# A change to a kernel

A Trainium2 kernel in raw Bass. Each change is traced through the code before it is run; then its result is given, and at the end why.

## The inputs

From the reference program:

~~~python
D_MODEL = 1024
BATCH = 1
SEQ = 256
DEPTH = 2
GRID_W = 64
CTX_LEN = 256
D_MIX = D_MODEL
GROUP_W = D_MIX // 4
GLA_HEADS = 4
GLA_DV = GROUP_W // GLA_HEADS
GLA_DK = GLA_DV // 2
GLA_QK_W = GLA_HEADS * GLA_DK
GLA_GATE_RANK = 16
GLA_GATE_NORM = 16.0
GLA_CHUNK = 64
CONF_WIDTH = 31
SC_WIDTH = 3
POOL_WINDOWS = (2, 4, 8, 16)
POOL_GROUPS = 4
POOL_GW = GROUP_W // POOL_GROUPS
N_GROUPS = 4
EXPERTS_PER_GROUP = 8
N_EXPERTS = N_GROUPS * EXPERTS_PER_GROUP
TOP_K_INNER = 2
D_EXPERT = D_MODEL // 2
MOE_BLOCK = 256
NORM_EPS = 1e-6
IN_SPLITS = (GLA_QK_W, GLA_QK_W, GROUP_W, GROUP_W, GLA_GATE_RANK, GLA_GATE_RANK,
             2 * GROUP_W, GROUP_W, GROUP_W, GROUP_W, GROUP_W)
N_IN = 2 * GLA_QK_W + 2 * GLA_GATE_RANK + 8 * GROUP_W
kernel_name = 'hybrid_parallel_group_flow_block'
_drawn_inputs = setup_inputs
def setup_inputs(seed: int = 0) -> dict:
    key = jax.random.key(seed)
    keys = iter(jax.random.split(key, 32))
    def rnd(shape, scale):
        return jax.random.normal(next(keys), shape, jnp.float32) * scale
    L, D = DEPTH, D_MODEL
    return {
        'x': rnd((BATCH, SEQ, D), 1.0),
        'c': rnd((BATCH, D), 1.0),
        'ctx': rnd((BATCH, CTX_LEN, D), 1.0),
        'c_ctx': rnd((D,), 1.0),
        'w_mod': rnd((L, D, 6 * D), 0.5 * D ** -0.5),
        'b_mod': rnd((L, 6 * D), 0.02),
        'g_norm1': 1.0 + rnd((L, D), 0.05),
        'g_norm2': 1.0 + rnd((L, D), 0.05),
        'w_in': rnd((L, D, N_IN), D ** -0.5),
        'gla_w_gate_f': rnd((L, GLA_GATE_RANK, GLA_QK_W), GLA_GATE_RANK ** -0.5),
        'gla_b_gate_f': rnd((L, GLA_QK_W), 0.1),
        'gla_w_gate_b': rnd((L, GLA_GATE_RANK, GLA_QK_W), GLA_GATE_RANK ** -0.5),
        'gla_b_gate_b': rnd((L, GLA_QK_W), 0.1),
        'gla_g_out': 1.0 + rnd((L, GROUP_W), 0.05),
        'conf_w_dw': rnd((L, CONF_WIDTH, GROUP_W), CONF_WIDTH ** -0.5),
        'conf_b_dw': rnd((L, GROUP_W), 0.02),
        'conf_ln_g': 1.0 + rnd((L, GROUP_W), 0.05),
        'conf_ln_b': rnd((L, GROUP_W), 0.02),
        'sc_w_dw': rnd((L, SC_WIDTH, GROUP_W), SC_WIDTH ** -0.5),
        'pool_w': rnd((L, POOL_GROUPS, POOL_GW, POOL_GW), POOL_GW ** -0.5),
        'pool_scale': 1.0 + rnd((L, GROUP_W), 0.1),
        'w_out': rnd((L, D_MIX, D), D_MIX ** -0.5),
        'router_w_group': rnd((L, D, N_GROUPS), D ** -0.5),
        'router_b_group': rnd((L, N_GROUPS), 0.01),
        'router_w_expert': rnd((L, D, N_EXPERTS), D ** -0.5),
        'router_b_expert': rnd((L, N_EXPERTS), 0.01),
        'expert_w_in': rnd((L, N_EXPERTS, D, 2 * D_EXPERT), D ** -0.5),
        'expert_w_out': rnd((L, N_EXPERTS, D_EXPERT, D), D_EXPERT ** -0.5),
        'g_final': 1.0 + rnd((D,), 0.05),
    }
def setup_inputs(seed=0):
    import zlib
    import numpy as np
    out = dict(_drawn_inputs(seed))
    spreads = {}
    factors = {'c_ctx': 2.983,
     'gla_w_gate_f': 2.752,
     'gla_b_gate_f': 5.475,
     'gla_w_gate_b': 3.403,
     'gla_b_gate_b': 8.0,
     'gla_g_out': 5.184,
     'conf_b_dw': 5.134,
     'conf_ln_g': 5.796,
     'conf_ln_b': 21.34,
     'router_b_group': 14.404,
     'router_b_expert': 21.91,
     'pool_scale': 3.177}
    for name, (base, spread) in spreads.items():
        noise = np.random.default_rng([zlib.crc32(name.encode()), seed]).standard_normal(out[name].shape)
        drawn = base * np.exp(spread * noise) if base else spread * noise
        out[name] = jnp.asarray(drawn.astype(out[name].dtype))
    for name, factor in factors.items():
        out[name] = (out[name] * factor).astype(out[name].dtype)
    return out
~~~

## The kernel

This version passes the check below. Parts that the changes do not touch are left out, as marked.

~~~python
import numpy as np
from contextlib import ExitStack
import concourse.bass as bass
from concourse import mybir
ALU = mybir.AluOpType
ACT = mybir.ActivationFunctionType
F32 = mybir.dt.float32
BF16 = mybir.dt.bfloat16
I32 = mybir.dt.int32
U32 = mybir.dt.uint32
AX_X = mybir.AxisListType.X
P = 128
D = 1024
KT = D // P
DEPTH = 2
# ... lines 16 to 18 left out
TILES = (SEQ + CTX) // P
GRID_W = 64
ROWS = SEQ // GRID_W
# ... lines 22 to 26 left out
RANK = 16
# ... lines 28 to 34 left out
NG = 4
EPG = 8
NE = NG * EPG
# ... lines 38 to 41 left out
AHEAD = BUFS - 1
BLK = 64
HALF = D // 2
# ... lines 45 to 50 left out
PADW = 8
PX = GRID_W + 2 * PADW
POOL_X = ROWS * PX
# ... lines 54 to 57 left out
def _const_layout():
    at = 0
# ... lines 60 to 93 left out
        nt = layer_tiles(l)
# ... lines 95 to 113 left out
def psum_jobs(l):
    nt = layer_tiles(l)
    jobs = [(("mod", 0), "A"), (("mod", 1), "A"), (("modT", 0), "D"), (("mod", 2), "A"), (("mod", 3), "A"),
            (("modT", 1), "D"), (("vec",), "D")]
    jobs += [(("norm", 0, k), "AD"[k % 2]) for k in range(KT)]
    jobs += [(("cgate", 0), "A"), (("ca", 0), "D"), (("cgate", 1), "A"), (("ca", 1), "D")]
# ... lines 120 to 136 stand in the diff
            jobs += [(("ty", t - 1), "A")]
    jobs += [(("ty", nt - 1), "A")]
# ... lines 139 to 147 stand in the diff
        self.keys = [k for k, _ in jobs]
        self.readers = [c for _, c in jobs]
        self.at = {k: i for i, k in enumerate(self.keys)}
# ... lines 151 to 173 left out
def build(nc, t_in, out):
    ctx = ExitStack()
    with ctx:
# ... lines 177 to 183 left out
        gates = sb("gates", [P, 2, D])
# ... lines 185 to 187 left out
        zT = sb("zT", [P, TILES * P])
# ... lines 189 to 196 left out
        wrt = sb("wrt", [P, KT, NE + NG])
        rbias = sb("rbias", [P, 1])
# ... lines 199 to 201 left out
        msb = sb("msb", [P, 2, 512])
# ... lines 203 to 215 left out
        hd = nc.dram_tensor("h_rows", [2 * TILES * P, HALF], F32, kind="Internal").ap()
        gd = nc.dram_tensor("gate_rows", [2 * 2 * DEPTH, D], F32, kind="Internal").ap()
        yd = nc.dram_tensor("y_rows", [2 * 2 * TILES * P, HALF], F32, kind="Internal").ap()
# ... lines 219 to 224 left out
        def bc(ap, axis, n):
            v = ap.unsqueeze(axis)
            shape = list(v.shape)
            shape[axis] = n
            return v.broadcast_to(shape)
        ident = const("ident")
        ones = const("ones")
        slot = [ring[:, s * SLOT:(s + 1) * SLOT] for s in range(6)]
        aT = actT[:, :].rearrange("p (k t) -> p k t", k=KT)
# ... lines 234 to 237 left out
        sg = conv[:, 0:1024].rearrange("p (m t) -> p m t", m=2)
        glu = conv[:, 1024:2048].rearrange("p (m t) -> p m t", m=2)
# ... lines 240 to 255 left out
        htok = states[:, 0:4096].rearrange("p (t d) -> p t d", t=TILES)
        oneh = work[:, 4096:6144].bitcast(BF16).rearrange("p (n s) -> p n s", s=512)
        iota = work[:, 2048:2560]
# ... lines 259 to 270 left out
        yin = states[:, 0:4096].rearrange("p (b j d) -> p b j d", b=2, j=2)
# ... lines 272 to 290 left out
        pos = sm(2 * TILES).rearrange("p (j t) -> p j t", j=2)
        cnt = sm(9)
# ... lines 293 to 296 left out
        lgT = work[:, 3328:3840]
        made, read_a, read_d = sem("made"), sem("read_a"), sem("read_d")
# ... lines 299 to 303 left out
        s_mpar = sem("modulation_params_loaded")
        s_par = sem("params_loaded")
        s_gs = sem("gate_rows_stored")
        s_gb = sem("gates_loaded")
        s_dve, s_act, s_pool = sem("vector_step"), sem("scalar_step"), sem("pool_step")
        s_setup = sem("pool_zeroed")
# ... lines 310 to 317 left out
        s_u = sem("conf_u_ready")
        s_sq = sem("conf_squared")
# ... lines 320 to 328 left out
        s_hd = sem("h_rows_stored")
        s_M = sem("choices_ready")
        s_oneh = sem("positions_onehot")
# ... lines 332 to 340 left out
        x_idx, x_gath, x_t1, x_xeT, x_g1, x_raw, x_t2, x_sil, x_hT, x_g2, x_y, x_scat = [
            [sem(f"x_{n}{l}") for l in range(DEPTH)] for n in x_names]
        s_w1 = sem("first_output_weighted")
        s_yin = [sem("y_loaded0"), sem("y_loaded1")]
# ... lines 345 to 350 left out
        jobs = PsumJobs([j for l in range(DEPTH) for j in psum_jobs(l)])
        chunks = Ring()
        for l in range(DEPTH):
            for n, key in enumerate(stream(l)):
                chunks.add(key, n % 4)
# ... lines 356 to 362 stand in the diff
            eng.wait_ge(made, i + 1)
            return PS[i % 8]
        def done(ins, who, l, *key):
            i = jobs.at[(l,) + key]
            jobs.taken[who].append(i)
            assert jobs.taken[who] == sorted(jobs.taken[who]) and jobs.upto[i][who] == len(jobs.taken[who]), key
            return ins.then_inc(read_a if who == "A" else read_d, 1)
        def got(eng, who, l, *key):
            eng.wait_ge(read_a if who == "A" else read_d, jobs.upto[jobs.at[(l,) + key]][who])
# ... lines 372 to 380 left out
        def yin_loads(l, t):
            b = t % 2
            return sum((LAYER_T[q] - b + 1) // 2 for q in range(l)) + t // 2 + 1
# ... lines 384 to 390 stand in the diff
        WIN = [(C_CONF, C_SC), (C_SC, C_XP), (C_XP, N_IN), (C_Q, C_G), (C_G, C_CONF)]
        ewin = t_in["expert_w_in"].rearrange("l e (p h k) n -> (l e) h p (k n)", h=2, k=4)
# ... lines 393 to 406 left out
        def route(dve, link, tt, ts, stt, shift_scale, l, nt):
            N = nt * P
# ... lines 409 to 411 left out
            bank = take(dve, l, "routerT")
# ... lines 413 to 422 stand in the diff
            rev4, rev32 = bc(const("rev4"), 1, nt), bc(const("rev32"), 1, nt)
# ... lines 424 to 441 left out
                    link(stt(lm, oh, -4.0 * BIG, lm, ALU.mult, ALU.add))
# ... lines 443 to 449 stand in the diff
                tt(rhs[j][:, 0:nt, NE:], oh, bc(hi[:, j, :], 2, NE), ALU.mult)
            bank = take(dve, l, "pos")
# ... lines 452 to 456 left out
            red(pos[:, 0, 0:nt], t1, ALU.add)
            link(red(pos[:, 1, 0:nt], t2, ALU.add))
# ... lines 459 to 466 stand in the diff
            done(ins, "D", l, "cnt")
            got(dve, "D", l, "cnt")
            red(cnt[0:NE, 8:9], cnt[0:NE, 1:8], ALU.add).then_inc(s_nb, 1)
# ... lines 470 to 491 left out
            dve.memset(stab[:, :, NE:], 2000000)
# ... lines 493 to 498 stand in the diff
        def _(sp):
            sp.dma_start(craw[:, 0, :], t_in["c"][0].rearrange("(p k) -> p k", k=KT)).then_inc(s_c, 16)
            sp.dma_start(craw[:, 1, :], t_in["c_ctx"].rearrange("(p k) -> p k", k=KT)).then_inc(s_c, 16)
            for l in range(DEPTH):
                for local, key in enumerate(stream(l)):
                    s, _ = chunks.where[key]
                    n = key[2]
                    if local >= 2:
                        sp.wait_ge(slot_ready[chunks.where[stream(l)[local - 2]][0]],
# ... lines 508 to 514 stand in the diff
                        sp.wait_ge(expert_free, NE * l - (s < 3))
                    if key[1] == "mod":
                        src = wmod[l][:, :, n * 512:(n + 1) * 512]
                    elif key[1] == "win":
                        src = win[l][:, :, WIN[n][0]:WIN[n][1]]
                    else:
                        src = wout[l][:, 4 * (1 - n):4 * (1 - n) + 4, :]
                    sp.dma_start(slot_view(key), src).then_inc(slot_ready[s], 16)
                for e in range(2):
                    for c in range(3):
                        s = 3 * e + c
                        if s < 4:
                            key = [k for k in stream(l) if chunks.where[k][0] == s][-1]
                            sp.wait_ge(made, jobs.at[last_use(key)] + 1)
                        else:
                            sp.wait_ge(made, jobs.at[(l, "out", LAYER_T[l] - 1, 1)] + 1)
                        src = ewout[NE * l + e] if c == 2 else ewin[NE * l + e, c]
                        sp.dma_start(slot[s], src).then_inc(slot_ready[s], 16)
                with sp.Fori(1, NE // 2) as pair:
                    e0 = pair * 2
                    for par in range(2):
                        sp.wait_ge(expert_free, e0 + (NE * l + par - 1))
                        sp.sem_inc(s_paced, 1)
                        for c in range(3):
# ... lines 539 to 545 left out
                            if c == 2:
                                src = ewout[bass.ds(e0 + (NE * l + par), 1), :, :].rearrange("o p n -> (o p) n")
                            else:
                                src = ewin[bass.ds(e0 + (NE * l + par), 1), c, :, :].rearrange("o p n -> (o p) n")
                            sp.dma_start(slot[3 * par + c], src).then_inc(slot_ready[3 * par + c], 16)
            for t in range(XT_TILES):
                sp.wait_ge(s_fin, t + 1)
                sp.dma_start(out[0, t * P:(t + 1) * P, :], X[:, t, :]).then_inc(s_out, 16)
            sp.wait_ge(s_out, 16 * XT_TILES)
        @block.gpsimd
        def _(pool):
# ... lines 557 to 561 left out
            pool.memset(csil[:, :, :], 0.0).then_inc(s_setup, 1)
            pool.memset(poolw[:, :, :], 0.0).then_inc(s_setup, 1)
            pool.memset(wgate[:, :], 0.0).then_inc(s_setup, 1)
            pool.memset(zT[:, :], 1.0).then_inc(s_setup, 1)
            for b in range(BUFS):
                pool.dma_start(spare[:, b:b + 1], t_in["c"][0, P * b:P * (b + 1)].rearrange("(p o) -> p o", o=1)) \
                    .then_inc(m_scat[b], 16)
# ... lines 569 to 584 stand in the diff
                pool.memset(S0, 0.0).then_inc(s_setup, 1)
                n = POOL_N if nt == TILES else POOL_X
                for m in range(2):
                    got(pool, "A", l, "pool", m)
                    a, b, src = pA, pB, pin[:, m, :]
# ... lines 590 to 595 left out
                    for q in range(2 if nt == TILES else 1):
                        for h, s in ((0, a), (1, b)):
# ... lines 598 to 601 left out
                                return z[ph, 0:POOL_X].rearrange("p (r w) -> p r w", r=ROWS)[:, :, PADW:PADW + GRID_W]
# ... lines 603 to 609 stand in the diff
                            pool.wait_ge(made, jobs.at[(l, "score", t - 1, d)] + 1)
                        got(pool, "A", l, "tq", d)
# ... lines 612 to 628 stand in the diff
                def gather(buf, e, value):
# ... lines 630 to 636 left out
                def gather_x(b, k, e):
                    at = (b + 1) * (NE + AHEAD) + e
                    pool.tensor_copy(gidx_x[:, :], row_g[:, bass.ds(at, 1)]).then_inc(x_idx[l], 1)
                    pool.tensor_copy(sidx_x[:, :], row_s[:, bass.ds(at, 1)]).then_inc(x_idx[l], 1)
# ... lines 641 to 655 left out
                row_g = gtab[:, :, :].rearrange("p b e -> p (b e)")
# ... lines 657 to 662 stand in the diff
                        pool.wait_ge(m_t1, e0 + (m0 + i + 1))
# ... lines 664 to 683 left out
                    pool.wait_ge(m_scat[i], 16 * ((NE // BUFS) * (l + 1) + 1))
# ... lines 685 to 694 stand in the diff
            def link(ins):
# ... lines 696 to 698 left out
            def copy(o, i, func=ACT.Copy, **kw):
                return act.activation(o, i, func, **kw)
            def load_params(l):
                n = 0
                def ld(o, i):
                    nonlocal n
                    act.dma_start(o, i).then_inc(s_par, 16)
                    n += 1
                b = t_in["b_mod"][l].rearrange("(i p k) -> p i k", p=P, k=KT)
                act.dma_start(bmod[:, :, :], b).then_inc(s_mpar, 16)
                for i in range(2):
                    src = t_in[f"g_norm{i + 1}"][l].rearrange("(p k) -> p k", k=KT)
                    act.dma_start(gnorm[:, i, :], src).then_inc(s_mpar, 16)
                row = lambda name: t_in[name][l:l + 1, :]
                ld(vecs[0:CONF_K, :], t_in["conf_w_dw"][l])
                ld(vecs[V_CB:V_CB + 1, :], row("conf_b_dw"))
                ld(vecs[V_LG:V_LG + 1, :], row("conf_ln_g"))
                ld(vecs[V_LB:V_LB + 1, :], row("conf_ln_b"))
                ld(vecs[V_SC:V_SC + SC_K, :], t_in["sc_w_dw"][l])
                ld(vecs[V_PS:V_PS + 1, :], row("pool_scale"))
                ld(wgate[0:RANK, 0:QK_W], t_in["gla_w_gate_f"][l])
                ld(wgate[RANK:2 * RANK, QK_W:2 * QK_W], t_in["gla_w_gate_b"][l])
                ld(wgate[2 * RANK:2 * RANK + 1, 0:QK_W], row("gla_b_gate_f"))
                ld(wgate[2 * RANK:2 * RANK + 1, QK_W:2 * QK_W], row("gla_b_gate_b"))
                ld(gout[:, :], row("gla_g_out").broadcast_to([P, GROUP_W]))
                for g in range(4):
                    h = 64 * (g % 2)
# ... lines 726 to 742 stand in the diff
                elif l and t < LAYER_T[l - 1]:
                    act.wait_ge(s_comb, sum(LAYER_T[:l - 1]) + t + 1)
                link(act.activation(xn[:, t, :], X[:, t, :], ACT.Square, accum_out=ss[:, t:t + 1]))
# ... lines 746 to 754 stand in the diff
                        root_of_squares(l, n, t)
                    if t >= 1 and l < DEPTH:
# ... lines 757 to 765 stand in the diff
                    for v in range(2 if tiles == TILES else 1):
                        ins = act.activation(aT[:, k, 256 * v:256 * v + 256], bank[:, 256 * v:256 * v + 256],
# ... lines 768 to 770 left out
            for l in range(DEPTH):
                nt = LAYER_T[l]
# ... lines 773 to 784 stand in the diff
                    bank = take(act, l, "cgate", m)
                    done(copy(sg[:, m, 0:N], bank[:, 0:N], ACT.Sigmoid), "A", l, "cgate", m)
# ... lines 787 to 792 left out
                act.wait_ge(s_setup, 4 + 2 * (l + 1))
                for m in range(2):
# ... lines 795 to 797 left out
                    if nt == TILES:
# ... lines 799 to 805 stand in the diff
                    ins = copy(o, bank[:, :].rearrange("p (t d c) -> p t d c", t=2, d=2), ACT.Abs)
                    done(ins, "A", l, "zw", i)
                got(act, "A", l, "zw", 1)
# ... lines 809 to 819 stand in the diff
                    bank = take(act, l, "cum", i)
# ... lines 821 to 847 left out
                for t in range(nt):
# ... lines 849 to 853 left out
                    if t >= 2:
                        act.wait_ge(s_y, sum(LAYER_T[:l]) + t - 1)
# ... lines 856 to 858 left out
                    copy(so, so, ACT.Sqrt, bias=const("eps"), scale=1.0 / DV).then_inc(s_ro, 1)
# ... lines 860 to 863 left out
# ... lines 864 to 886 stand in the diff
                    act.wait_ge(made_sem, value)
                    copy(r, bank[:, :]).then_inc(up, 1)
                def silu(bank, s, made_sem, value, up):
                    act.wait_ge(made_sem, value)
                    copy(s, bank[:, :].rearrange("p (k n) -> p k n", k=4)[:, :, 0:BLK], ACT.Silu).then_inc(up, 1)
# ... lines 892 to 908 left out
        def _(pe):
            mm = pe.matmul
            tr = pe.transpose
            freed = {"A": 0, "D": 0}
            def open_(l, *key):
                i = jobs.at[(l,) + key]
                assert i == jobs.next, (key, jobs.keys[jobs.next])
                jobs.next += 1
                if i >= 8:
                    for c in jobs.readers[i - 8]:
                        if jobs.upto[i - 8][c] > freed[c]:
                            freed[c] = jobs.upto[i - 8][c]
                            pe.wait_ge(read_a if c == "A" else read_d, freed[c])
                return PS[i % 8]
# ... lines 923 to 934 left out
            def mod_T(l, i):
                got(pe, "A", l, "mod", 2 * i + 1)
                bank = open_(l, "modT", i)
                for h in range(2):
                    rows = msb[:, h, :].rearrange("p (q k) -> p k q", k=KT)
                    for k in range(KT):
                        ins = mm(bank[64 * h:64 * h + 64, 2 * k:2 * k + 2], rows[:, k, :], const("sel"),
                                 start=True, stop=True)
                ins.then_inc(made, 1)
# ... lines 944 to 951 left out
            for l in range(DEPTH):
                nt = LAYER_T[l]
                N = nt * P
# ... lines 955 to 969 left out
                def channels(w, m, *key):
# ... lines 971 to 974 left out
                    return ins.then_inc(made, 1)
# ... lines 976 to 987 left out
# ... lines 988 to 994 stand in the diff
                    bank = open_(l, "zw", i)
                    for t in range(2):
                        a = (2 * i + t) * P
# ... lines 998 to 1014 stand in the diff
                    ins = mm(bank[:, 0:N], ones, sg[:, m, 0:N], start=m == 0, stop=m == 1)
                ins.then_inc(made, 1)
                got(pe, "D", l, "zw", 1)
                for i, name in enumerate(("cum_f", "after", "cum_b", "prev")):
                    bank = open_(l, "cum", i)
                    mm(bank[:, :], const(name), la[:, i // 2, :, :].rearrange("p t c -> p (t c)"), start=True,
                       stop=True).then_inc(made, 1)
# ... lines 1022 to 1026 left out
                ins.then_inc(made, 1)
                w = chunk(l, "win", 3)
                for t in range(TILES):
# ... lines 1030 to 1038 left out
                    for m in range(2):
                        bank = open_(l, "pm", m)
                        rows = pin[:, m, 0:POOL_X].rearrange("p (r w) -> p r w", r=ROWS)[:, :, PADW:PADW + GRID_W]
# ... lines 1042 to 1048 left out
                for d in range(2):
# ... lines 1050 to 1052 left out
                    for name, j in (("tq", 0), ("tk", 1)):
# ... lines 1054 to 1056 left out
                        ins.then_inc(made, 1)
                for t in (2, 3, 0, 1):
                    for par in range(2):
# ... lines 1060 to 1064 left out
                        ins.then_inc(made, 1)
                got(pe, "A", l, "tk", 1)
                n_y = sum(LAYER_T[:l])
                def rows_T(t):
                    pe.wait_ge(s_y, n_y + t + 1)
                    bank = open_(l, "ty", t)
# ... lines 1071 to 1082 stand in the diff
                        pe.wait_ge(s_S, l + 1)
                    bank = open_(l, "o", t)
# ... lines 1085 to 1095 left out
                    ins.then_inc(made, 1)
# ... lines 1097 to 1104 left out
                for t in range(nt):
                    got(pe, "A", l, "ty", t)
                    for h in range(2):
# ... lines 1108 to 1112 left out
                        ins.then_inc(made, 1)
                norm_T(l, 1, nt)
                got(pe, "A", l, "norm", 1, KT - 2)
# ... lines 1116 to 1122 stand in the diff
                for t in range(nt):
                    ins = tr(bank[:, t * (NE + NG):(t + 1) * (NE + NG)], lgT[0:NE + NG, t * P:(t + 1) * P],
                             ident[0:NE + NG, 0:NE + NG])
                ins.then_inc(made, 1)
                for t in range(nt):
                    for h in range(2):
                        bank = open_(l, "htok", t, h)
                        for k in range(4):
                            ins = tr(bank[:, k * P:(k + 1) * P], aT[:, 4 * h + k, t * P:(t + 1) * P], ident)
# ... lines 1132 to 1138 stand in the diff
                for t in range(nt):
# ... lines 1140 to 1142 left out
                ins.then_inc(made, 1)
                bank = open_(l, "cnt")
# ... lines 1145 to 1164 stand in the diff
                got(pe, "D", l, "extra")
# ... lines 1166 to 1231 left out
        def _(dve):
# ... lines 1233 to 1242 left out
            def invert_rms(l, n, t):
                dve.wait_ge(s_ss, norm_base(l, n) + t + 1)
                dve.reciprocal(rstd[:, t:t + 1], rstd[:, t:t + 1]).then_inc(s_rstd, 1)
            def combine(l, t):
                dve.wait_ge(s_w1, sum(LAYER_T[:l]) + t + 1)
                if t == 0:
                    dve.wait_ge(s_gb, 16 * GATE_LOADS[l, 5])
                y1, y2 = yin[:, t % 2, 0, :], yin[:, t % 2, 1, :]
                link(stt(y1, y2, wt[:, 1, t:t + 1], y1, ALU.mult, ALU.add))
                link(tt(y1, y1, gates[:, t // XT_TILES, :], ALU.mult))
                tt(X[:, t, :], X[:, t, :], y1, ALU.add).then_inc(s_comb, 1)
            def shift_scale(l, i):
                n, what = (0, i) if i < 2 else (1, i - 3)
                bank = take(dve, l, "modT", i)
                m = bank[:, 0:2 * KT].rearrange("p (k v) -> p v k", v=2)
                b = bc(bmod[:, i, :], 1, 2)
                if i in (2, 5):
                    done(tt(gvec[:, i // 5, :, :], m, b, ALU.add), "D", l, "modT", i)
                    return
                if what == 0:
                    done(tt(modv[:, n, 0, :, :], m, b, ALU.add), "D", l, "modT", i)
                else:
                    ins = tt(mt, m, b, ALU.add)
                    done(ins, "D", l, "modT", i)
                    got(dve, "D", l, "modT", i)
                    stt(modv[:, n, 1, :, :], mt, 1.0, bc(gnorm[:, n, :], 1, 2), ALU.add,
                        ALU.mult).then_inc(s_modv, 1)
# ... lines 1270 to 1315 left out
            for l in range(DEPTH):
                nt = LAYER_T[l]
# ... lines 1318 to 1337 stand in the diff
                    bank = take(dve, l, "ca", m)
# ... lines 1339 to 1346 left out
                dve.sem_inc(s_u, 1)
# ... lines 1348 to 1404 left out
                def masked(t):
                    for d in range(2):
                        bank = take(dve, l, "score", t, d)
                        mask = bc(const("cum_b" if d else "cum_f"), 1, HEADS)
                        ins = tt(scm[:, d, :].rearrange("p (h i) -> p h i", h=HEADS),
                                 bank[:, :].rearrange("p (h i) -> p h i", h=HEADS), mask, ALU.mult)
                        done(ins, "D", l, "score", t, d)
                masked(0)
                for n in range(1, NCH):
                    for d in range(2):
                        c, p = ORDER[d][n], ORDER[d][n - 1]
                        v = step(stt(S[:, d, c, :], S[:, d, p, :], dec[:, d, c:c + 1], S[:, d, c, :], ALU.mult, ALU.add))
# ... lines 1417 to 1431 stand in the diff
                    dve.tensor_reduce(so, sq, AX_X, ALU.add).then_inc(s_so, 1)
# ... lines 1433 to 1441 left out
                dve.wait_ge(s_gb, 16 * GATE_LOADS[l, 2])
# ... lines 1443 to 1517 left out
~~~

## The check

Each version is built for the chip and then run in the instruction-level simulator with its race detector on. The run must end, and the outputs must be finite and agree with the reference within bounds. A version can fail by a data race, a semaphore race, a deadlock, NaN or inf, wrong values, a read of memory that it has not written, or a refusal by the build. The simulator fills memory that was never written with NaN and refuses most reads of bytes that still belong to an earlier tile.

## Change 1, to the kernel above

~~~diff
--- before.py
+++ after.py
@@ -120,17 +120,19 @@
     jobs += [(("scb", 0), "A"), (("scb", 1), "A"), (("scc", 0), "A"), (("scc", 1), "A")]
     jobs += [(("scx", 0), "D"), (("scx", 1), "D"), (("pool", 0), "A"), (("pool", 1), "A")]
     jobs += [(("z",), "A")]
-    jobs += [(("zw", 0), "AD"), (("zw", 1), "AD")]
+    jobs += [(("zw", 0), "AD"), (("zw", 1), "AD"), (("mean",), "D")]
     jobs += [(("g", t), "A") for t in range(nt)]
-    jobs += [(("mean",), "D"), (("var",), "A")]
+    jobs += [(("var",), "A")]
     jobs += [(("cum", i), "A") for i in range(4)] + [(("dec",), "A")]
     jobs += [(("qkv", 0), "A"), (("pm", 0), "D"), (("pm", 1), "D")]
     jobs += [(("qkv", t), "A") for t in range(1, TILES)]
     jobs += [(("mod", 4), "A"), (("mod", 5), "A")]
     jobs += [(("tq", 0), "A"), (("tk", 0), "A"), (("modT", 2), "D"), (("tq", 1), "A"), (("tk", 1), "A")]
     jobs += [(("kv", t, par), "D") for t in (2, 3, 0, 1) for par in range(2)]
+    jobs += [(("score", 0, 0), "D"), (("score", 0, 1), "D")]
     for t in range(nt):
-        jobs += [(("score", t, 0), "D"), (("score", t, 1), "D")]
+        if t + 1 < nt:
+            jobs += [(("score", t + 1, 0), "D"), (("score", t + 1, 1), "D")]
         jobs += [(k, "A" if k[0] == "mod" else "D") for k in fillers(l).get(t, [])]
         jobs += [(("o", t), "AD")]
         if t:
@@ -139,9 +141,9 @@
     jobs += [(("out", t, h), "D") for t in range(nt) for h in range(2)]
     jobs += [(("norm", 1, k), "AD"[k % 2]) for k in range(KT)]
     jobs += [(("router",), "A"), (("routerT",), "D")]
-    jobs += [(("htok", t, h), "AD"[h]) for t in range(nt) for h in range(2)]
-    jobs += [(("mod", 10), "A"), (("mod", 11), "A"), (("modT", 5), "D")]
-    jobs += [(("pos",), "D"), (("cnt",), "D"), (("slots",), "D"), (("extra",), "D")]
+    jobs += [(("htok", t, h), "A") for t in range(nt) for h in range(2)]
+    jobs += [(("mod", 10), "A"), (("mod", 11), "A")]
+    jobs += [(("pos",), "D"), (("cnt",), "D"), (("slots",), "D"), (("extra",), "D"), (("modT", 5), "D")]
     return [((l,) + k, c) for k, c in jobs]
 class PsumJobs:
     def __init__(self, jobs):
@@ -356,7 +358,7 @@
             for e in range(NE):
                 for c in range(3):
                     chunks.add((l, "expert", e, c), 3 * (e % 2) + c)
-        N_PAR = 19
+        N_PAR = 21
         LAYER_T = [layer_tiles(l) for l in range(DEPTH)]
         def take(eng, l, *key):
             i = jobs.at[(l,) + key]
@@ -384,7 +386,7 @@
         GATE_LOADS = {}
         for l in range(DEPTH):
             for i in (2, 5):
-                GATE_LOADS[l, i] = max(GATE_LOADS.values(), default=0) + (2 if l < DEPTH - 1 else 1)
+                GATE_LOADS[l, i] = len(GATE_LOADS) + 1
         wmod = [t_in["w_mod"][l].rearrange("(p k) n -> p k n", k=KT) for l in range(DEPTH)]
         win = [t_in["w_in"][l].rearrange("(p k) n -> p k n", k=KT) for l in range(DEPTH)]
         wout = [t_in["w_out"][l].rearrange("(k p) n -> p k n", p=P) for l in range(DEPTH)]
@@ -413,10 +415,6 @@
             ins = dve.tensor_copy(big_t(logit), bank[:, 0:nt * (NE + NG)].rearrange("p (t n) -> p t n", t=nt))
             done(ins, "D", l, "routerT")
             got(dve, "D", l, "routerT")
-            for t in range(nt):
-                bank = take(dve, l, "htok", t, 1)
-                ins = dve.tensor_copy(htok[:, t, HALF:D], bank[:, :])
-                done(ins, "D", l, "htok", t, 1)
             lg, le = big_t(logit)[:, :, NE:], big_t(logit)[:, :, 0:NE]
             gm, cm, dv, e2, den, pg, v1, v2 = [small_t(z) for z in rr]
             d4, e4, c4, o4 = [big_t(z) for z in r4]
@@ -443,7 +441,6 @@
             tt(M, oh1, oh2, ALU.add).then_inc(s_M, 1)
             ins = tt(dv, v2, v1, ALU.subtract)
             ins.then_inc(s_ddh, 1)
-            shift_scale(l, 5)
             hi = const(f"hi{l}").rearrange("p (j t) -> p j t", j=2)
             for j, oh in enumerate((oh1, oh2)):
                 ts(rhs[j][:, 0:nt, 0:NE], oh, const("tok1"), None, ALU.mult)
@@ -459,8 +456,8 @@
             dve.wait_ge(s_iota, l + 1)
             for j in range(2):
                 for t in range(nt):
-                    ins = ts(oneh[:, j * nt + t, 0:N], iota[:, 0:N], pos[:, j, t:t + 1], None, ALU.is_equal)
-            ins.then_inc(s_oneh, 1)
+                    ts(oneh[:, j * nt + t, 0:N], iota[:, 0:N], pos[:, j, t:t + 1], None,
+                       ALU.is_equal).then_inc(s_oneh, 1)
             bank = take(dve, l, "cnt")
             link(dve.tensor_copy(cnt[0:NE, 0:1], bank[0:NE, 0:1]))
             ins = ts(cnt[0:NE, 1:8], const("thr", NE)[:, 0:7], bank[0:NE, 0:1], None, ALU.is_lt)
@@ -493,6 +490,7 @@
             bank = take(dve, l, "extra")
             ins = dve.tensor_copy(xtab[0:1, :], bank[0:1, 0:2 * NE])
             done(ins, "D", l, "extra")
+            shift_scale(l, 5)
         GATHERS = [len(range(b, NE + AHEAD, BUFS)) for b in range(BUFS)]
         block = ctx.enter_context(nc.Block())
         @block.sync
@@ -508,7 +506,7 @@
                                    chunks.where[stream(l)[local - 2]][1])
                     if l and local == 4:
                         for b in range(2):
-                            sp.wait_ge(s_yin[b], 32 * yin_loads(l - 1, LAYER_T[l - 1] - 2 + b))
+                            sp.wait_ge(s_yin[b], 16 * yin_loads(l - 1, LAYER_T[l - 1] - 2 + b))
                     if local >= 4:
                         sp.wait_ge(made, jobs.at[last_use(stream(l)[local - 4])] + 1)
                     elif l:
@@ -569,16 +567,17 @@
             for l in range(DEPTH):
                 nt = LAYER_T[l]
                 vs = 2 if l < DEPTH - 1 else 1
-                def load_gates(i):
+                def store_gates(i):
                     g = i // 5
                     got(pool, "D", l, "modT", i)
                     row = 2 * (2 * l + g)
                     pool.dma_start(gd[row:row + 2, :].rearrange("v (p k) -> p v k", k=KT),
                                    gvec[:, g, :, :]).then_inc(s_gs, 16)
+                def load_gates(i):
+                    g = i // 5
                     pool.wait_ge(s_gs, 16 * (2 * l + g + 1))
-                    for v in range(vs):
-                        pool.dma_start(gates[:, v, :], gd[row + v:row + v + 1, :].broadcast_to([P, D])) \
-                            .then_inc(s_gb, 16)
+                    row = 2 * (2 * l + g)
+                    pool.dma_start(gates[:, 0:vs, :], bc(gd[row:row + vs, :], 0, P)).then_inc(s_gb, 16)
                 if l:
                     pool.wait_ge(s_comb, sum(LAYER_T[:l]))
                 pool.memset(pin[:, :, :], 0.0).then_inc(s_setup, 1)
@@ -603,7 +602,6 @@
                             link(pool.tensor_tensor(mid(s), mid(s), mid(inv), ALU.mult))
                             link(pool.tensor_tensor(mid(src), mid(s), mid(src), ALU.subtract))
                     pool.sem_inc(s_pdiff, 1)
-                load_gates(2)
                 for t in range(nt):
                     for d in range(2):
                         if t:
@@ -612,17 +610,20 @@
                         pool.tensor_tensor(qbd[:, d, :].rearrange("p (h i) -> p h i", h=HEADS),
                                            bc(qdT[:, d, t * P:(t + 1) * P], 1, HEADS), bc(const("heads"), 2, P),
                                            ALU.mult).then_inc(s_qbd, 1)
+                    if t == 0:
+                        store_gates(2)
+                load_gates(2)
                 pool.wait_ge(made, jobs.at[(l, "router")] + 1)
                 pool.iota(iota, pattern=[[1, 512]], base=0, channel_multiplier=0,
                           allow_small_or_imprecise_dtypes=True).then_inc(s_iota, 1)
                 pool.wait_ge(s_res, sum(LAYER_T[:l + 1]))
-                load_gates(5)
-                got(pool, "D", l, "extra")
+                pool.wait_ge(made, jobs.at[(l, "slots")] + 1)
                 pool.memset(xg[:, :, :], 0.0).then_inc(s_pool, 1)
                 pool.memset(xg_x, 0.0).then_inc(s_pool, 1)
                 steps[0] += 2
                 pool.wait_ge(s_pool, steps[0])
-                pool.wait_ge(s_hd, 16 * sum(LAYER_T[:l + 1]))
+                got(pool, "D", l, "extra")
+                pool.wait_ge(s_hd, 16 * (l + 1))
                 rows_h = hd[0:2 * nt * P, :]
                 rows_y = yd[0:4 * nt * P, :]
                 m0 = (NE + 1) * l
@@ -657,6 +658,8 @@
                 row_s = stab[:, :, :].rearrange("p b e -> p (b e)")
                 for e in range(AHEAD):
                     gather(e, e, (NE + AHEAD) * l + e + 1)
+                store_gates(5)
+                load_gates(5)
                 with pool.Fori(0, NE // BUFS) as turn:
                     e0 = turn * BUFS
                     for i in range(BUFS):
@@ -685,10 +688,8 @@
                 for t in range(nt):
                     if t >= 2:
                         pool.wait_ge(s_comb, sum(LAYER_T[:l]) + t - 1)
-                    for j in range(2):
-                        a = 2 * P * (j * nt + t)
-                        src = yd[a:a + 2 * P, :].rearrange("(p h) n -> p (h n)", h=2)
-                        pool.dma_start(yin[:, t % 2, j, :], src).then_inc(s_yin[t % 2], 16)
+                    src = yd[0:4 * nt * P, :].rearrange("(j t p h) n -> t p j (h n)", j=2, t=nt, h=2)[t]
+                    pool.dma_start(yin[:, t % 2, :, :], src).then_inc(s_yin[t % 2], 16)
         @block.scalar
         def _(act):
             steps = [0]
@@ -726,17 +727,22 @@
                     ld(poolw[h:h + 64, g // 2, h:h + 64], t_in["pool_w"][l, g])
                 ld(wre[:, :, :], t_in["router_w_expert"][l].rearrange("(p k) n -> p k n", k=KT))
                 ld(wrg[:, :, :], t_in["router_w_group"][l].rearrange("(p k) n -> p k n", k=KT))
-                ld(rbias[0:NE, :], t_in["router_b_expert"][l:l + 1, :].rearrange("o n -> n o"))
-                ld(rbias[NE:NE + NG, :], t_in["router_b_group"][l:l + 1, :].rearrange("o n -> n o"))
+                for g in (0, 64):
+                    ld(rbias[g:g + NE, :], t_in["router_b_expert"][l:l + 1, :].rearrange("o n -> n o"))
+                    ld(rbias[g + NE:g + NE + NG, :], t_in["router_b_group"][l:l + 1, :].rearrange("o n -> n o"))
                 assert n == N_PAR, n
             act.dma_start(cst[:, :], t_in["consts"]).then_inc(s_cst, 16)
             act.dma_start(X[:, 0:XT_TILES, :], t_in["x"][0].rearrange("(t p) d -> p t d", p=P)).then_inc(s_in, 16)
             act.dma_start(X[:, XT_TILES:, :], t_in["ctx"][0].rearrange("(t p) d -> p t d", p=P)).then_inc(s_in, 16)
-            act.wait_ge(s_setup, 4)
-            load_params(0)
+            act.wait_ge(s_setup, 1)
             act.wait_ge(s_c, 32)
             for v in range(2):
                 act.activation(csil[:, :, v], craw[:, v, :], ACT.Silu).then_inc(s_csil, 1)
+            act.wait_ge(s_setup, 4)
+            load_params(0)
+            def mod_rows(l, n):
+                bank = take(act, l, "mod", n)
+                done(copy(msb[:, n % 2, :], bank[:, :]), "A", l, "mod", n)
             def root_of_squares(l, n, t):
                 if n == 1:
                     act.wait_ge(s_res, sum(LAYER_T[:l]) + t + 1)
@@ -746,9 +752,12 @@
                 copy(rstd[:, t:t + 1], ss[:, t:t + 1], ACT.Sqrt, bias=const("eps"), scale=1.0 / D).then_inc(s_ss, 1)
             def norm(l, n, tiles):
                 outputs = LAYER_T[l - 1] if l and n == 0 else 0
+                if outputs and l < DEPTH:
+                    mod_rows(l, 0)
+                    mod_rows(l, 1)
                 for t in range(-1 if outputs else 0, tiles + 1):
                     if t + 1 < outputs:
-                        act.wait_ge(s_yin[(t + 1) % 2], 32 * yin_loads(l - 1, t + 1))
+                        act.wait_ge(s_yin[(t + 1) % 2], 16 * yin_loads(l - 1, t + 1))
                         y1 = yin[:, (t + 1) % 2, 0, :]
                         copy(y1, y1, scale=wt[:, 0, t + 1:t + 2]).then_inc(s_w1, 1)
                     if 0 <= t < tiles:
@@ -757,9 +766,9 @@
                         act.wait_ge(s_rstd, norm_base(l, n) + t)
                         act.activation(xn[:, t - 1, :], X[:, t - 1, :], ACT.Copy,
                                        scale=rstd[:, t - 1:t]).then_inc(s_xn, 1)
-            def mod_rows(l, n):
-                bank = take(act, l, "mod", n)
-                done(copy(msb[:, n % 2, :], bank[:, :]), "A", l, "mod", n)
+                    if outputs and l < DEPTH and t == 1:
+                        mod_rows(l, 2)
+                        mod_rows(l, 3)
             def modulate(l, n, tiles):
                 for k in range(0, KT, 2):
                     bank = take(act, l, "norm", n, k)
@@ -773,12 +782,13 @@
                 N = nt * P
                 vs = 2 if l < DEPTH - 1 else 1
                 n_y = sum(LAYER_T[:l])
-                for n in range(4):
-                    mod_rows(l, n)
                 if l == 0:
                     act.wait_ge(s_cst, 16)
                     act.wait_ge(s_in, 32)
                 norm(l, 0, TILES)
+                if l == 0:
+                    for n in range(4):
+                        mod_rows(l, n)
                 act.wait_ge(s_modv, 2 * l + 1)
                 modulate(l, 0, TILES)
                 for m in range(2):
@@ -799,7 +809,9 @@
                         ins = copy(pin[:, m, POOL_X + PADW:POOL_X + PADW + CTX], bank[:, SEQ:SEQ + CTX])
                     done(ins, "A", l, "pool", m)
                 bank = take(act, l, "z")
-                done(copy(zT[0:2 * RANK, :], bank[0:2 * RANK, :]), "A", l, "z")
+                for t in range(TILES):
+                    ins = copy(zT[0:2 * RANK, t * P:(t + 1) * P], bank[2 * RANK * t:2 * RANK * (t + 1), 0:P])
+                done(ins, "A", l, "z")
                 for i in range(2):
                     bank = take(act, l, "zw", i)
                     o = lab[:, :, 2 * i:2 * i + 2, :].rearrange("p d t c -> p t d c")
@@ -809,11 +821,11 @@
                 flat = lab.rearrange("p d t c -> p (d t c)")
                 link(copy(flat, flat, ACT.Exp, scale=-1.0))
                 copy(flat, flat, ACT.Ln, bias=1.0).then_inc(s_lab, 1)
+                got(act, "D", l, "mean")
+                copy(sg[:, :, 0:N], glu[:, :, 0:N], ACT.Square).then_inc(s_sq, 1)
                 for t in range(nt):
                     bank = take(act, l, "g", t)
                     done(copy(qkvg[:, t, 512:768], bank[:, 0:256], ACT.Silu), "A", l, "g", t)
-                got(act, "D", l, "mean")
-                copy(sg[:, :, 0:N], glu[:, :, 0:N], ACT.Square).then_inc(s_sq, 1)
                 bank = take(act, l, "var")
                 done(copy(u[:, 0, 0:N], bank[:, 0:N], ACT.Sqrt, bias=const("eps"), scale=1.0 / GROUP_W), "A", l, "var")
                 for i, outs in enumerate((((0, 1.0), (1, -1.0)), ((2, 1.0),), ((3, 1.0), (4, -1.0)), ((5, 1.0),))):
@@ -864,23 +876,26 @@
                 act.wait_ge(s_modv, 2 * l + 2)
                 modulate(l, 1, nt)
                 bank = take(act, l, "router")
-                done(copy(lgT[0:NE + NG, 0:N], bank[0:NE + NG, 0:N], ACT.Identity, bias=rbias[0:NE + NG, :]),
-                     "A", l, "router")
+                for g in range(2):
+                    rows = slice(64 * g, 64 * g + NE + NG)
+                    ins = copy(lgT[0:NE + NG, N // 2 * g:N // 2 * (g + 1)], bank[rows, 0:N // 2], ACT.Identity,
+                               bias=rbias[rows, :])
+                done(ins, "A", l, "router")
                 for t in range(nt):
-                    bank = take(act, l, "htok", t, 0)
-                    done(copy(htok[:, t, 0:HALF], bank[:, :]), "A", l, "htok", t, 0)
+                    for h in range(2):
+                        bank = take(act, l, "htok", t, h)
+                        done(copy(htok[:, t, HALF * h:HALF * (h + 1)], bank[:, :]), "A", l, "htok", t, h)
+                got(act, "A", l, "htok", nt - 1, 1)
+                dst = hd[0:2 * nt * P, :].rearrange("(t p h) n -> p t (h n)", t=nt, h=2)
+                act.dma_start(dst, htok[:, 0:nt, :]).then_inc(s_hd, 16)
                 mod_rows(l, 10)
                 mod_rows(l, 11)
                 act.wait_ge(s_ddh, 2 * l + 1)
                 copy(r4[1][:, 0:nt, :], r4[0][:, 0:nt, :], ACT.Exp).then_inc(s_eg, 1)
-                for t in range(nt):
-                    got(act, "A", l, "htok", t, 0)
-                    got(act, "D", l, "htok", t, 1)
-                    dst = hd[2 * P * t:2 * P * (t + 1), :].rearrange("(p h) n -> p (h n)", h=2)
-                    act.dma_start(dst, htok[:, t, :]).then_inc(s_hd, 16)
                 act.wait_ge(s_ddh, 2 * l + 2)
                 copy(rr[3][:, 0:nt], rr[2][:, 0:nt], ACT.Exp).then_inc(s_eg, 1)
                 got(act, "D", l, "extra")
+                got(act, "D", l, "modT", 5)
                 if l + 1 < DEPTH:
                     load_params(l + 1)
                 def hidden(bank, r, made_sem, value, up):
@@ -988,7 +1003,9 @@
                 w = chunk(l, "win", 4)
                 bank = open_(l, "z")
                 for k in range(KT):
-                    ins = mm(bank[0:2 * RANK, :], w[:, k, 256:288], aT[:, k, :], start=k == 0, stop=k == KT - 1)
+                    for t in range(TILES):
+                        ins = mm(bank[2 * RANK * t:2 * RANK * (t + 1), 0:P], w[:, k, 256:288],
+                                 aT[:, k, t * P:(t + 1) * P], start=k == 0, stop=k == KT - 1)
                 ins.then_inc(made, 1)
                 got(pe, "A", l, "z")
                 for i in range(2):
@@ -998,17 +1015,17 @@
                         ins = mm(bank[:, 256 * t:256 * t + 256], zT[0:2 * RANK + 1, a:a + P],
                                  wgate[0:2 * RANK + 1, :], start=True, stop=True)
                     ins.then_inc(made, 1)
+                pe.wait_ge(s_u, l + 1)
+                bank = open_(l, "mean")
+                for m in range(2):
+                    ins = mm(bank[:, 0:N], ones, u[:, m, 0:N], start=m == 0, stop=m == 1)
+                ins.then_inc(made, 1)
                 for t in range(nt):
                     bank = open_(l, "g", t)
                     for k in range(KT):
                         ins = mm(bank[:, 0:256], aT[:, k, t * P:(t + 1) * P], w[:, k, 0:256], start=k == 0,
                                  stop=k == KT - 1)
                     ins.then_inc(made, 1)
-                pe.wait_ge(s_u, l + 1)
-                bank = open_(l, "mean")
-                for m in range(2):
-                    ins = mm(bank[:, 0:N], ones, u[:, m, 0:N], start=m == 0, stop=m == 1)
-                ins.then_inc(made, 1)
                 pe.wait_ge(s_sq, l + 1)
                 bank = open_(l, "var")
                 for m in range(2):
@@ -1071,12 +1088,16 @@
                     for m in range(2):
                         ins = tr(bank[:, m * P:(m + 1) * P], qkvg[:, t, 512 + m * P:640 + m * P], ident)
                     ins.then_inc(made, 1)
-                for t in range(nt):
+                def scores(t):
                     for d in range(2):
                         pe.wait_ge(s_qbd, 2 * (n_y + t) + d + 1)
                         bank = open_(l, "score", t, d)
                         mm(bank[:, :], kiT[:, d, t * P:(t + 1) * P], qbd[:, d, :], start=True,
                            stop=True).then_inc(made, 1)
+                scores(0)
+                for t in range(nt):
+                    if t + 1 < nt:
+                        scores(t + 1)
                     for k in fillers(l).get(t, []):
                         (mod_product if k[0] == "mod" else mod_T)(l, k[1])
                     if t == 0:
@@ -1116,7 +1137,9 @@
                 got(pe, "D", l, "norm", 1, KT - 1)
                 bank = open_(l, "router")
                 for k in range(KT):
-                    ins = mm(bank[0:NE + NG, 0:N], wrt[:, k, :], aT[:, k, 0:N], start=k == 0, stop=k == KT - 1)
+                    for g in range(2):
+                        ins = mm(bank[64 * g:64 * g + NE + NG, 0:N // 2], wrt[:, k, :],
+                                 aT[:, k, N // 2 * g:N // 2 * (g + 1)], start=k == 0, stop=k == KT - 1)
                 ins.then_inc(made, 1)
                 got(pe, "A", l, "router")
                 bank = open_(l, "routerT")
@@ -1132,7 +1155,6 @@
                         ins.then_inc(made, 1)
                 mod_product(l, 10)
                 mod_product(l, 11)
-                mod_T(l, 5)
                 pe.wait_ge(s_M, l + 1)
                 M = l32[5]
                 bank = open_(l, "pos")
@@ -1145,20 +1167,21 @@
                 for t in range(nt):
                     ins = mm(bank[0:NE, 0:1], M[:, t, :], ones[:, 0:1], start=t == 0, stop=t == nt - 1)
                 ins.then_inc(made, 1)
-                pe.wait_ge(s_oneh, l + 1)
                 bank = open_(l, "slots")
-                for b in range(2 * nt):
-                    for i in range(2 * nt):
+                for i in range(2 * nt):
+                    pe.wait_ge(s_oneh, 2 * sum(LAYER_T[:l]) + i + 1)
+                    for b in range(2 * nt):
                         for w in range(2):
                             ins = mm(bank[BLK * w:BLK * (w + 1), 2 * NE * b:2 * NE * (b + 1)],
                                      oneh[:, i, BLK * b:BLK * (b + 1)], rhs[i // nt][:, i % nt, :],
-                                     start=i == 0, stop=i == 2 * nt - 1)
+                                     start=i == 0, stop=i == 2 * nt - 1, skip_group_check=True)
                 ins.then_inc(made, 1)
                 pe.wait_ge(s_nb, l + 1)
                 bank = open_(l, "extra")
                 mm(bank[0:1, 0:NE], cnt[0:NE, 8:9], const("before", NE)[:, 0:NE], start=True, stop=True)
                 mm(bank[0:1, NE:2 * NE], cnt[0:NE, 8:9], const("ident", NE)[:, 0:NE], start=True,
                    stop=True).then_inc(made, 1)
+                mod_T(l, 5)
                 for c, s in (("A", read_a), ("D", read_d)):
                     pe.wait_ge(s, jobs.upto[jobs.next - 1][c])
                     freed[c] = jobs.upto[jobs.next - 1][c]
@@ -1318,20 +1341,26 @@
                 N = nt * P
                 vs = 2 if l < DEPTH - 1 else 1
                 n_y = sum(LAYER_T[:l])
-                dve.wait_ge(s_mpar, 16 * 3 * (l + 1))
-                shift_scale(l, 0)
-                shift_scale(l, 1)
+                for t in range(TILES + 1):
+                    if l and t == 0:
+                        dve.wait_ge(s_mpar, 16 * 3 * (l + 1))
+                        shift_scale(l, 0)
+                    if l and t < LAYER_T[l - 1]:
+                        combine(l - 1, t)
+                    if t:
+                        invert_rms(l, 0, t - 1)
+                    if l and t == 1:
+                        shift_scale(l, 1)
+                if l == 0:
+                    dve.wait_ge(s_mpar, 16 * 3)
+                    shift_scale(l, 0)
+                    shift_scale(l, 1)
                 bank = take(dve, l, "vec")
                 ins = dve.tensor_copy(chv[:, :, :], bank[:, 0:2 * VEC_ROWS].rearrange("p (m v) -> p m v", m=2))
                 done(ins, "D", l, "vec")
                 got(dve, "D", l, "vec")
                 dve.tensor_copy(wrt[:, :, 0:NE], wre[:, :, :])
                 dve.tensor_copy(wrt[:, :, NE:], wrg[:, :, :])
-                for t in range(TILES + 1):
-                    if l and t < LAYER_T[l - 1]:
-                        combine(l - 1, t)
-                    if t:
-                        invert_rms(l, 0, t - 1)
                 dve.wait_ge(s_modv, 2 * l + 1)
                 modulate(l, 0, TILES)
                 for m in range(2):
@@ -1417,15 +1446,15 @@
                     dve.wait_ge(s_dve, v)
                 dve.sem_inc(s_S, 1)
                 for t in range(nt):
-                    if t:
-                        masked(t)
+                    bank = take(dve, l, "o", t)
+                    if t + 1 < nt:
+                        masked(t + 1)
                     for k in fillers(l).get(t, []):
                         if k[0] == "modT":
                             shift_scale(l, k[1])
                     got(dve, "A", l, "g", t)
                     g = qkvg[:, t, 512:768]
                     link(tt(g, g, gout[:, :], ALU.mult))
-                    bank = take(dve, l, "o", t)
                     got(dve, "A", l, "o", t)
                     sq = ex[:, t % 2, 0:2, :].rearrange("p t c -> p (t c)").rearrange("p (h v) -> p h v", h=HEADS)
                     so = sso[:, HEADS * t:HEADS * (t + 1)]
~~~

### Trace

1. Hunks in order.
 - `psum_jobs`: `mean` moves before the `g` jobs, scores run one tile ahead, both `htok` halves go to reader A, and `modT 5` goes last.
 - `N_PAR` goes from 19 to 21. `GATE_LOADS` becomes one load per gate.
 - `route`: the `htok` copies and `shift_scale(l, 5)` leave their old places, `s_oneh` is incremented per tile, and `shift_scale(l, 5)` comes after `extra`.
 - SP: the `s_yin` wait goes from 32 to 16 per tile.
 - Pool: `load_gates` splits into store and load, the memsets of `xg` wait on `slots`, `s_hd` counts 16 per layer, and `yin` is one DMA.
 - ACT: two `rbias` copies, `csil` earlier, `mod_rows` moved into and after `norm`, `z` and `router` unpacked from quadrants, `Square` before `g`, one `h_rows` store.
 - PE: `z` in four column tiles, `mean` moved, scores ahead, `router` in two tiles, the `slots` loops swapped with `skip_group_check=True`, `mod_T(l, 5)` after `extra`.
 - DVE: the norm loop is interleaved with `shift_scale`, and `masked(t + 1)` comes before the output of t.

2. Job order for `mean`. PE opens `zw` 0, 1, `mean`, `g`, `var`, matching the list. PE waits `s_u >= l + 1`, signalled by DVE's `dve.sem_inc(s_u, 1)`. ACT's Square waits `got(act, "D", l, "mean")`, signals `s_sq`, then drains `g`; PE's `var` waits `s_sq`. The g banks need nothing from ACT beyond an eight-job-old release. No cycle appears here.

3. Scores ahead. PE runs `scores(0)`, then `scores(1)`, fillers, `o 0`. Could `masked(1)` overwrite `scm` while `o 0` reads it? DVE first runs `bank = take(dve, l, "o", t)`, which waits for `made` of `o 0`, so PE has finished reading. Pool's overwrite of `qbd` for t waits `made` of `("score", t - 1, d)`. PE's `o 0` needs `masked(0)`, which DVE does before its state steps. At the last t both `t + 1 < nt` guards skip. The protocol holds.

4. Counts. `GATE_LOADS` gives 1, 2, 3, 4, one load of 16 each; `combine` waits 16 × `GATE_LOADS[l, 5]`. `yin` posts 16 per tile, and both waits use `16 * yin_loads`. `s_hd` posts 16 per layer against `16 * (l + 1)`. The four `rbias` loads replace two, so 19 + 2 = 21. For `s_oneh`, layer 0 posts 8 and layer 1 posts 4; the wait `2 * sum(LAYER_T[:l]) + i + 1` is 1..8, then 9..12 (nt is 4, then 2). All agree.

5. Early `csil`. ACT waits `s_setup >= 1`; the first setup memset is `pool.memset(csil...)`, and the Trainium skill's GPSIMD page says an instruction completes only when all eight cores are done. Later memsets are on the same FIFO. `load_params` keeps its wait for 4.

6. Layer 1 start. ACT runs `mod_rows` 0 and 1, PE makes `modT 0`, DVE reads it in `shift_scale(l, 0)` and then runs `combine(0, 0)`. At t = 1 DVE does `combine`, `invert_rms` of tile 0, then `shift_scale(l, 1)`; ACT at t = 1 has `s_comb` and `s_rstd` already coming, then drains `mod` 2 and 3, which feed `modT 1`. Layer 0 runs `norm` first on both engines. Neither side waits on something the other does later.

7. `z` in column tiles: outputs at partitions 0, 32, 64, 96, columns 0:128, with k outer and t inner. Four accumulation groups are open in one bank. Does one group's start clear another's bits? The zero region is bank × the quadrants written; each group has its own quadrant of 32, so they are independent. `router` writes 36 partitions at 0 and at 64, rounded to quadrants 0-1 and 2-3, also disjoint. ACT reads `bank[rows, 0:N // 2]` with `rbias[rows, :]` loaded at 64 to 100.

8. `modT 5` now follows `extra` on PE and DVE. ACT waits for it before `load_params(l + 1)`, which protects `bmod`; Pool's `store_gates(5)` waits for it too, and `load_gates(5)` waits for the store. `gates` was last read before `s_res`, which Pool has already awaited. The `yd` pattern `(j t p h) n -> t p j (h n)` merges contiguous h, n and matches the old rows 2P(j·nt + t).

9. `slots`. Old order: b outer, i inner, so each 64-column group finished before the next began. New order: `for i`, then `for b`, then `for w`, with `start=i == 0`. In layer 0 each b writes columns 64b to 64b + 63, and eight b fill 512 fp32, one bank. Question: does the start of b = 1 disturb b = 0? The outputs for a given w are partitions 64w to 64w + 63, the same two quadrants for every b. At i = 0, b = 0 clears the bank's bits there and sets columns 0:64. Then b = 1 with start clears all 512 columns' bits again and sets only 64:128. After b = 7 only columns 448:512 are set.

10. At i = 1, b = 0 has start False and finds clear bits: it overwrites columns 0:64 and sets the bits. So i = 0's product is dropped for b = 0 to 6 and kept only for b = 7. From i = 2 on, everything accumulates. The Trainium skill's PSUM page states this case: two open groups in one bank × quadrant cannot both use `first_mm`; the second clears the first's bits and the next matmul overwrites, without an error. `skip_group_check=True` moves no bits; by its name it only silences a check.

11. What is lost: i = 0 is j = 0, t = 0, the first choice of tokens 0 to 127. `pos` ranks them first within their experts, so they stand in low blocks, certainly below b = 7 (positions 448 and up). Their slot entries stay 0 unless another tile has that position, which ranking excludes. Each (token, first choice) pair of that tile vanishes from the tables.

12. Consequence. The lines turning slots into `gtab` and `stab` are left out; the `dve.memset(stab[:, :, NE:], 2000000)` and the zeroing of `xg` suggest empty entries are skipped by the row bound. Then rows of `yd` for j = 0, t = 0 are never scattered in layer 0. `yd` is an Internal DRAM tensor with no printed initialising write, so the `yin` load brings NaN. `copy(y1, y1, scale=wt[...])` and `combine` put it in `X[:, 0, :]`.

13. Ranking. The dropped contribution is certain on every schedule. Forecast: NaN from unwritten `yd` rows reaches tile 0 in layer 0's combine. Forecast: NaN from unwritten `yd` rows reaches tile 0 in layer 0's combine; finite wrong values are the alternative if the unseen table code defines the empty slot otherwise.

Verdict before the run: it produces NaN or inf (chance of passing: 4 in 100).

### Result

The version produced NaN or inf.

~~~text
NonfiniteError: y_rows has 131072 nan elements, 50%
~~~

## Trying a fix

Steps 9 to 12 found this fault. The 131072 NaN elements are 128 × 1024, the unscattered first-choice rows of tile 0; 50% fits the two-choice `yin` source of 262144. Only `b == 0` may start the bank, once per `w`, keeping the change's i-outer order.

~~~diff
--- before.py
+++ after.py
@@ -1175,5 +1175,5 @@
                             ins = mm(bank[BLK * w:BLK * (w + 1), 2 * NE * b:2 * NE * (b + 1)],
                                      oneh[:, i, BLK * b:BLK * (b + 1)], rhs[i // nt][:, i % nt, :],
-                                     start=i == 0, stop=i == 2 * nt - 1, skip_group_check=True)
+                                     start=i == 0 and b == 0, stop=i == 2 * nt - 1, skip_group_check=True)
                 ins.then_inc(made, 1)
                 pe.wait_ge(s_nb, l + 1)
~~~

At i = 0 the start of b = 0 clears the bits of its two quadrants, once for each `w`. Later b find clear bits and overwrite their own 64 columns; every i from 1 adds. Eight blocks fill exactly 512 columns, and layer 1 uses 256. No wait or count moves. The remaining risk is a fault behind the NaN, in layer 1's reordered start or left-out aliases; the printed orders traced closed, so a pass is likely. Chance of passing: 86 in 100.

The patched version passed the check.

The run confirms that starting at `b == 0` cures the lost products in the simulator; the patched version was not run on a chip. Nothing is given up: the i-outer order and per-tile `s_oneh` waits stay. No other hunk was tested alone. On trn2 another cure is to zero the bank from VectorE before the group and give no matmul the start flag. The "unscattered first-choice rows" rest on left-out table lines.

## Why change 1 failed

The Trainium skill's PSUM page gives the deciding rule: on trn2 a starting matmul clears the written bits of its whole bank on the quadrants it writes, and leaves the data. Before the change b was outer, so each block's two groups, one per w in its own quadrants, ended before the next block's start. A chip would lose the same products, as the page measures, with no error raised.

The trace in hindsight. The forecast of NaN from `yd` was right, and steps 9 and 10, which decided it, hold. The message names `y_rows` itself, so it does not show the NaN reaching `combine` or `X`, as step 12 has it. Step 11's "certainly below b = 7" rested on a ranking whose lines are left out, and step 12's unscattered rows rested on unseen table code. The message names neither tile nor layer. The patched version keeps every other hunk of the change, so the closures in steps 2 to 8 agree with that run in the simulator; it settles nothing about the chip.

To carry over. When a loop swap makes several accumulation groups in one PSUM bank and the same quadrants open at once, check that their columns are disjoint and that only the first matmul issued there carries the start flag, or, on trn2, that the region is zeroed first and no matmul carries it; `skip_group_check=True` does not change what a start clears.
